# A change to a kernel

A Trainium2 kernel in raw Bass. Each change is traced through the code before it is run; then its result is given, and at the end why.

## The inputs

From the reference program:

~~~python
D_MODEL = 1024
BATCH = 1
SEQ = 256
DEPTH = 1
HEAD_DIM = 64
N_FOX_HEADS = 8
N_DSA_HEADS = 8
N_IDX_HEADS = 4
IDX_DIM = 64
TOPK_MAX = 256
Q_BLOCK = 128
N_BUCKETS = 32
MAX_DISTANCE = 128
D_FF = 4 * D_MODEL
EPS = 1e-6
FOX_W = N_FOX_HEADS * HEAD_DIM
DSA_W = N_DSA_HEADS * HEAD_DIM
SPLIT_SIZES = [
    FOX_W, FOX_W, FOX_W,
    N_FOX_HEADS,
    DSA_W, DSA_W, DSA_W,
    N_IDX_HEADS * IDX_DIM,
    IDX_DIM,
    N_IDX_HEADS,
    D_MODEL, D_MODEL,
]
D_IN = int(sum(SPLIT_SIZES))
SPLIT_POINTS = [int(v) for v in np.cumsum(SPLIT_SIZES)[:-1]]
DEPTH_2 = 2
CHUNK = 64
MEM_LEN = 256
N_A_LAYERS = DEPTH_2 // 2
N_B_LAYERS = DEPTH_2 - N_A_LAYERS
MEM_HEADS = 4
MEM_HEAD_DIM = 64
MEM_W = MEM_HEADS * MEM_HEAD_DIM
MAIN_W = D_MODEL - MEM_W
CONV_W = MAIN_W
CONV_K = 3
DIFF_HEAD_DIM = 64
DIFF_HEADS = MAIN_W // (2 * DIFF_HEAD_DIM)
DIFF_QK = DIFF_HEADS * DIFF_HEAD_DIM
ROPE_DIM = DIFF_HEAD_DIM // 4
ROPE_THETA = 500000.0
D_FF_2 = 4 * D_MODEL
SUBLN_EPS = 1e-5
def setup_inputs(seed=0):
    out = dict(first_inputs(seed))
    for name, value in second_inputs(seed + 1).items():
        if name != "x":
            out[name + "_2"] = value
    return out
def setup_inputs(seed=0):
    import zlib
    import numpy as np
    out = dict(_drawn_inputs(seed))
    spreads = {}
    factors = {'g_norm1': 3.106,
     'b_forget': 4.674,
     'g_norm2': 2.995,
     'norm_mlp_2': 4.221,
     'b_q_norm_2': 8.0,
     'b_lam_2': 3.909,
     'b_subln_2': 8.0,
     'kv_norm_2': 6.675,
     'k_norm_2': 8.0,
     'mem_norm_2': 8.0,
     'mem_q_norm_2': 8.0,
     'mem_k_norm_2': 8.0}
    for name, (base, spread) in spreads.items():
        noise = np.random.default_rng([zlib.crc32(name.encode()), seed]).standard_normal(out[name].shape)
        drawn = base * np.exp(spread * noise) if base else spread * noise
        out[name] = __import__('jax').numpy.asarray(drawn.astype(out[name].dtype))
    for name, factor in factors.items():
        out[name] = (out[name] * factor).astype(out[name].dtype)
    return out
~~~

## The kernel

This version passes the check below. Parts that the changes do not touch are left out, as marked.

~~~python
from contextlib import ExitStack
import numpy as np
import concourse.bass as bass
from concourse import mybir
F32 = mybir.dt.float32
F32R = mybir.dt.float32r
ALU = mybir.AluOpType
ACT = mybir.ActivationFunctionType
AX = mybir.AxisListType
P = 128
T = 256
TT = T // P
D = 1024
KT = D // P
# ... lines 15 to 33 left out
V_C, V_ADA, V_G1, V_G2, V_GF, V_MIX, V_MLP, V_KV, V_MEM = 0, 8, 56, 64, 72, 80, 96, 112, 120
V_CONV, V_SUBLN, V_BQ, V_K, V_MQ, V_MK = 128, 146, 147, 148, 149, 151
V_COLUMNS = 153
RING = 4
# ... lines 38 to 42 left out
ADA_FIRST = 8
def plan_loads():
    order = [("w", 0), ("a", 0), ("w", 1), ("a", 1), ("a", 2), ("w", 2)] + [("a", a) for a in range(3, ADA_FIRST)]
    order += [("w", 3), ("w", 4)]
    a = ADA_FIRST
    for n in range(5, N_UNITS):
        order.append(("w", n))
        if a < ADA_UNITS and n % 5 != 4:
            order.append(("a", a))
            a += 1
    return order
def plan_units(w):
    units = []
    def n_unit(name, src, col, user, pieces=None):
        cols = src.rearrange("(k p) n -> p k n", p=P)
        pieces = pieces or [(0, col, 256)]
        units.append(("N", name, [(at, cols[:, :, c:c + width]) for at, c, width in pieces], user))
    def k_unit(name, src, row, col, user=None):
        rows = src[row:row + 512, col:col + 512].rearrange("(k p) n -> p k n", p=P)
        units.append(("K", name, [(0, rows)], user))
# ... lines 63 to 70 stand in the diff
    for l in range(2):
        n_unit(f"mem{l}.k", w["w_mem_kv"][l], 0, "a")
        n_unit(f"mem{l}.v", w["w_mem_kv"][l], MEM_W, "a")
    w_in = w["w_in"]
    n_unit("idx.k", w_in, 0, "a", [(0, C_KI, 64), (64, C_KI, 128), (192, C_F, 64)])
    n_unit("idx.q", w_in, C_QI, "a")
    for c in (C_QF, C_KF, C_VF):
        n_unit("fox", w_in, c, "a")
        n_unit("fox", w_in, c + 256, "a")
    for i in range(4):
        n_unit("gate.fox", w_in, C_GF + 256 * i, "a")
# ... lines 82 to 94 left out
    for c, user in ((MAIN_W, "a"), (2 * MAIN_W, "v"), (0, "v")):
# ... lines 96 to 123 left out
J_MEM, J_H1, J_FOX, J_DSA, J_MERGED, J_H2, J_MLP0 = 0, 4, 8, 10, 12, 16, 20
J_H4, J_YM0, J_CONV, J_H5, J_MLP1 = 36, 40, 41, 44, 48
J_KV, J_MIX1, J_YM1, J_DIFF, J_H7, J_MLP2 = 64, 68, 72, 73, 76, 80
G_FOX, G_DSA, G_M0, G_M1 = 0, 4, 8, 10
class Count:
    def __init__(self):
        self.n, self.turn, self.per = 0, None, 0
    def up(self, k=1):
# ... lines 132 to 137 left out
        self.turn, self.per, self.entered = turn, per, self.n
# ... lines 139 to 141 left out
        self.turn = None
def host_tables():
    t = np.arange(P)
    ident = np.eye(P, dtype=np.float32)
# ... lines 146 to 149 left out
    consts = np.concatenate([ident, ones, heads2, causal], 1)
    chunks = np.concatenate([chunk, np.zeros((P, P), np.float32), chunk], 1)
    half = 8
# ... lines 153 to 171 left out
    return {"consts": consts, "chunks": chunks, "rope": rope, "buckets": buckets}
def two_blocks(nc, x, mem, w, vectors, tables, out):
    units = plan_units(w)
    assert len(units) == N_UNITS
    loads = plan_loads()
    slot_of, value_of, slot_count = {}, {}, [0] * RING
    for i, (kind, n) in enumerate(loads):
# ... lines 179 to 192 stand in the diff
    power_no = {name: i for i, name in enumerate(POWERS)}
    spread_no = {name: i for i, name in enumerate(SPREAD)}
    root_at, root_columns = {}, 0
    for name in POWERS:
        root_at[name] = root_columns
        root_columns += 2 if name.startswith("sum") else 8
    qk_no = {name: i for i, name in enumerate(QK_NORMS)}
    rope_no = {name: i for i, name in enumerate(ROPES)}
    ctx = ExitStack()
    with ctx:
        def sb(name, shape, dt=F32):
            return ctx.enter_context(nc.sbuf_tensor(name, shape, dt))
        def sem(name):
            return ctx.enter_context(nc.semaphore(name))
        w_raw = sb("w_raw", [P, RING, 2048])
# ... lines 208 to 215 stand in the diff
        qk = sb("qk", [P, 8, T])
        v_tok = sb("v_tok", [P, TT, 512])
        big = sb("big", [P, 16, T])
        head_bias = sb("head_bias", [P, HEADS, 384])
        idx = sb("idx", [P, 384])
        probs = sb("probs", [P, 2, 512])
        probsT = sb("probsT", [P, 2, 512])
        y_tok = sb("y_tok", [P, TT, 512])
        mem_k = sb("mem_k", [P, 2, 2, T])
        mem_v = sb("mem_v", [P, 2, TT, MEM_W])
        consts = sb("consts", [P, 4 * P])
        vec = sb("vec", [P, V_COLUMNS])
        ada = sb("ada", [P, 48])
        gs = sb("gs", [P, 2, KT])
# ... lines 230 to 237 left out
        ident, ones, heads2, causal = (consts[:, i * P:i * P + P] for i in range(4))
# ... lines 239 to 252 left out
        head_ones = heads2.rearrange("p (h d) -> p h d", d=HD)[:, :, 0]
        S_WI, S_MAX, S_NMAX, S_SUM, S_INV, S_DOT, S_LAM, S_NLAM = 8, 16, 20, 24, 32, 36, 38, 40
        S_DMAX, S_DNMAX, S_DSUM, S_DINV, S_OSS, S_ORSTD = 44, 52, 60, 68, 76, 80
        bank = [ctx.enter_context(nc.psum_tensor(f"bank{i}", [P, 512], F32)) for i in range(8)]
        lin, acc, ps_ada, ps_misc = bank[0:2], bank[2:6], bank[6], bank[7]
        SKEW = 384 + 1
        bias_dram = nc.dram_tensor("bias_rows", (HEADS, P * SKEW), F32, kind="Internal").ap()
        raw_full = [sem(f"raw_full{s}") for s in range(RING)]
# ... lines 261 to 267 stand in the diff
        vec_ready, sq_summed = sem("vec_ready"), sem("sq_summed")
        ada_used, ada_copied, ada_vector, ada_scaled, ada_part_sum = (sem(s) for s in (
            "ada_used", "ada_copied", "ada_vector", "ada_scaled", "ada_part_sum"))
        ada_done, ada_ready = sem("ada_done"), sem("ada_ready")
        xt_ready, sq_ready, sq_used, root_ready, spread_full, spread_read = (sem(s) for s in (
            "xt_ready", "sq_ready", "sq_used", "root_ready", "spread_full", "spread_read"))
        qk_normed, rope_cos, rope_done = (sem(s) for s in ("qk_normed", "rope_cos", "rope_done"))
        f_in, f_exp, f_ln, f_ready, sel_ready, f_bc, f_copied, fox_bias = (sem(s) for s in (
            "f_in", "f_exp", "f_ln", "f_ready", "sel_ready", "f_bc", "f_copied", "fox_bias"))
        idx_mm, idx_relu, idx_added, picked, dsa_bias = (sem(s) for s in (
            "idx_mm", "idx_relu", "idx_added", "picked", "dsa_bias"))
        score_mm, score_max, exp_done, turned, turned_copied, y_turned, y_copied = (sem(s) for s in (
            "score_mm", "score_max", "exp_done", "turned", "turned_copied", "y_turned", "y_copied"))
        branch_done, half_done = sem("branch_done"), sem("half_done")
        lam_dots, lam_exp = sem("lam_dots"), sem("lam_exp")
        d_score, d_max, d_exp, mixed, d_turned, d_copied, o_copied, o_sq, o_var, o_rstd, o_scaled = (sem(s) for s in (
            "d_score", "d_max", "d_exp", "mixed", "d_turned", "d_copied", "o_copied", "o_sq", "o_var", "o_rstd", "o_scaled"))
        CAUSAL_BLOCKS, CAUSAL_SPAN = [(0, 0, 0), (1, 0, 128), (1, 1, 256)], [(0, 128), (128, 384)]
# ... lines 286 to 289 left out
        def _(sp):
# ... lines 291 to 296 left out
            def slot_free(kind, n):
# ... lines 298 to 301 left out
                if kind == "w":
                    sp.wait_ge(lo_w, m + 1)
# ... lines 304 to 311 left out
            def load_ada(a):
                slot_free("a", a)
                s = slot_of["a", a]
                cols = w["w_ada"].rearrange("(k p) n -> p k n", p=P)[:, :, 256 * a:256 * a + 256]
                sp.dma_start(w_raw[:, s, :].rearrange("p (k n) -> p k n", k=KT), cols).then_inc(raw_full[s], 16)
# ... lines 317 to 319 left out
            def load_mlp(n0, up, down):
# ... lines 321 to 324 left out
                with sp.Fori(0, MLP_LOOPS) as turn:
                    for k in range(BODY):
                        n = n0 + 6 + k
                        is_up = k % 4 < 2
# ... lines 329 to 331 left out
                        sp.wait_ge(lo_w, free)
                        if is_up:
                            sp.dma_start(slot_view(n, 0, 256), up_cols[:, :, bass.ds(at, 256)])\
                                .then_inc(raw_full[n % RING], 16)
                        else:
                            c0 = 512 * (k % 2)
                            sp.dma_start(w_raw[:, n % RING, :].rearrange("p (j k n) -> p j k n", j=1, k=4),
                                         down_rows[:, bass.ds(at, 1), :, c0:c0 + 512]).then_inc(raw_full[n % RING], 16)
                for n in range(n0 + 30, n0 + 32):
                    load_unit(n)
            sp.dma_start(consts[:, :], tables["consts"]).then_inc(consts_in, 16)
            for half in range(2):
                sp.dma_start(memT[:, 4 * half:4 * half + 4, :], mem[:, 4 * half:4 * half + 4, :]).then_inc(mem_in[half], 16)
            sp.dma_start(vec[:, :], tables["vec"]).then_inc(vec_in, 16)
# ... lines 346 to 376 left out
        @block.tensor
        def _(pe):
            pairs = Count()
            def mm(dst, lhsT, rhs, start, stop):
                return pe.matmul(dst, lhsT, rhs, start=start, stop=stop, skip_group_check=True)
            def into_misc(name):
                if misc_no[name]:
# ... lines 384 to 391 stand in the diff
                banks = banks or [lin[lin_bank[n]]]
                kts, nts = (KT, 2) if units[n][0] == "N" else (4, 4)
                wh = w_hi[:, n % RING, :].rearrange("p (k n) -> p k n", k=kts)
                wl = w_lo[:, n % RING, :].rearrange("p (k n) -> p k n", k=kts)
                order = [(kt, nt) for kt in range(kts) for nt in range(nts)]
                if bank_order:
                    order = [(kt, 2 * b + i) for b in range(nts // 2) for kt in range(kts) for i in range(2)]
                steps = [(kt, nt, i) for kt, nt in order for i in range(3)]
                if job is not None:
                    steps = [(kt, nt, i) for kt, nt in order for i in (0, 2)] + [(kt, nt, 1) for kt, nt in order]
                parts, started = ((wh, hi), (wh, lo), (wl, hi)), set()
                for at, (kt, nt, i) in enumerate(steps):
                    if job is not None and kt % 2 == 0 and nt == 0 and i != 2:
                        pe.wait_ge(fresh_lo if i == 1 else fresh_hi, job + kt // 2 + 1)
                    a, b = parts[i]
                    bank_no = nt // 2
                    last = mm(banks[bank_no][:, (nt % 2) * T:(nt % 2) * T + T], a[:, kt, nt * P:nt * P + P],
                              b[:, first_tile + kt, :], start and bank_no not in started,
                              all(n != nt for _, n, _ in steps[at + 1:]))
                    started.add(bank_no)
                    if bank_order and kt == kts - 1 and nt == 1 and i == 2:
                        last.then_inc(half_done, 1)
                last.then_inc(unit_done, 1)
            def part(n, pair, hi, lo, first=False, last=False, products="hl"):
                wh, wl = (t[:, n % RING, :].rearrange("p (k n) -> p k n", k=KT) for t in (w_hi, w_lo))
# ... lines 417 to 423 left out
                if last:
                    ins.then_inc(unit_done, 1)
            def product_two(n, hi, lo, pairs, early=0):
                start_unit(n, None)
                for at, (pair, job) in enumerate(pairs[:early]):
                    pe.wait_ge(fresh_hi, job + 1)
                    part(n, pair, hi, lo, first=at == 0, products="h")
                for at, (pair, job) in enumerate(pairs[:early]):
                    if at == 0:
                        start_unit(n + 1, None)
                    part(n + 1, pair, hi, lo, first=at == 0, products="h")
                for at, (pair, job) in enumerate(pairs):
                    if at < early:
                        continue
                    pe.wait_ge(fresh_hi, job + 1)
                    for m in range(2):
                        if at == 0 and m == 1:
                            start_unit(n + 1, None)
                        part(n + m, pair, hi, lo, first=at == 0, products="h")
                for m in range(2):
                    for at, (pair, job) in enumerate(pairs):
                        pe.wait_ge(fresh_lo, job + 1)
# ... lines 446 to 451 stand in the diff
                wl = w_lo[:, n % RING, :].rearrange("p (k n) -> p k n", k=KT)
                for kt in range(KT):
                    for tt in range(TT):
                        for i, (a, b) in enumerate(((hi, wh), (lo, wh), (hi, wl))):
                            last = mm(lin[lin_bank[n]][:, tt * T:tt * T + T], a[:, kt, tt * P:tt * P + P], b[:, kt, :],
                                      kt == 0 and tt == 0 and i == 0, kt == KT - 1 and i == 2)
                last.then_inc(unit_done, 1)
            def ada_row_unit(j):
                slot = slot_of["a", 2 * j]
                tiles = w_raw[:, slot, :].rearrange("p (k n) -> p k n", k=KT)
# ... lines 462 to 486 left out
            def spread_sum(s, bank):
                name = f"sum{s}"
                pe.wait_ge(root_ready, power_no[name] + 1)
                if bank is ps_ada:
                    pe.wait_ge(spread_read, spread_no[name])
                for tt in range(TT):
                    at = root_at[name] + tt
                    last = mm(bank[:, tt * P:tt * P + P], root[:, at:at + 1].to_broadcast([P, P]), ident, True, True)
                last.then_inc(spread_full, 1)
            def qk_squares(name, n):
                into_misc("qk." + name)
                pe.wait_ge(evac_a, evac_value[n])
# ... lines 499 to 515 left out
            def rotate(name, src):
                into_misc("rope." + name)
                pe.wait_ge(qk_normed, qk_no["qk." + name] + 1)
                mm(ps_misc[:, :], perm, src, True, True).then_inc(misc_full, 1)
# ... lines 520 to 535 left out
            def attention(name, n_pairs, q_tile, k_tile, values, blocks, span, filler):
                scores(q_tile(0), k_tile(0), span)
                for g in range(n_pairs):
# ... lines 539 to 551 left out
                    for odd in range(2):
                        pe.wait_ge(turned_copied, 2 * G + odd + 1)
                        for tt in range(TT):
                            mine = [(s, c0) for t, s, c0 in blocks if t == tt]
                            for i, (s, c0) in enumerate(mine):
                                at = (2 * odd + tt) * HD
                                last = mm(ps_misc[:, at:at + HD], probsT[:, odd, c0:c0 + P], values(2 * g + odd, s),
                                          i == 0, i == len(mine) - 1)
                    last.then_inc(misc_full, 1)
            def finish_stream(n, hi, lo, s):
                product(n + 2, hi, lo)
                add_squares(s, 0)
                add_squares(s, 1)
                product(n + 3, hi, lo)
# ... lines 566 to 571 stand in the diff
            pe.wait_ge(vec_ready, 1)
            product(0, u_hi, u_lo, job=J_MEM)
            ada_row_unit(0)
            for q in range(4):
                add_squares(1, q)
            product_tok(1, u_hi, u_lo)
            qk_squares("mem0", 0)
            spread_sum(1, acc[3])
# ... lines 580 to 582 left out
            mm(ps_misc[0:HEADS, 0:384], rel[0:33, :], buckets[0:33, :], True, True).then_inc(misc_full, 1)
# ... lines 584 to 593 left out
            for n in range(N_IDX, N_GF):
# ... lines 595 to 603 left out
                if n == 5:
                    into_misc("wi")
                    pe.wait_ge(evac_a, evac_value[4])
# ... lines 607 to 609 left out
                if n == 6:
                    pe.wait_ge(evac_a, evac_value[5])
# ... lines 612 to 631 left out
            pe.wait_ge(evac_a, evac_value[11])
# ... lines 633 to 640 left out
            pe.wait_ge(fresh_ready, J_DSA)
            pe.wait_ge(evac_a, evac_value[N_GD - 1])
            attention("dsa", 4, lambda g: qk[:, g, :], lambda g: qk[:, 4 + g, :],
                      lambda h, s: v_tok[:, s, h * HD:h * HD + HD], CAUSAL_BLOCKS, CAUSAL_SPAN,
                      lambda g: with_ada(N_GD + g, product))
            product(N_BR, u_hi, u_lo, 0, acc[0:2], job=J_FOX)
            product(N_BR + 1, u_hi, u_lo, 0, acc[2:4])
            pe.wait_ge(misc_read, misc_no["dsa3"] + 1)
            to_T(acc[0:2], y_tok, y_turned, lambda q: pe.wait_ge(branch_done, q + 1))
            pe.wait_ge(fresh_ready, J_MERGED)
            product(N_BR + 2, u_hi, u_lo, 4, acc[0:2], job=J_DSA)
            pe.wait_ge(branch_done, 4)
            product(N_BR + 3, u_hi, u_lo, 4, acc[2:4], bank_order=True)
            product_two(N_OUT, h_hi, h_lo, in_order(J_MERGED), early=2)
# ... lines 655 to 670 stand in the diff
                    for k in range(2):
                        up(n0 + 6 + 4 * k, turn)
                        down(n0 + 8 + 4 * k, 1 + k, turn)
                down(n0 + 30, FF_STEPS - 1, last=True)
            pe.wait_ge(fresh_ready, J_H2)
            mlp(N_MLP0, 2, J_H2, J_MLP0)
            into_misc("sum3")
            pe.wait_ge(sq_summed, 1)
            for j in range(2):
                for tt in range(TT):
                    last = mm(ps_misc[:, 2 * j + tt:2 * j + tt + 1], sq_sum[:, j, tt * P:tt * P + P], ones[:, 0:1], True, True)
# ... lines 682 to 761 left out
            pe.wait_ge(fresh_ready, J_YM1 + 1)
            pe.wait_ge(evac_a, evac_value[N_V + 2])
            d_scores(0)
            for h in range(DIFF_HEADS):
# ... lines 766 to 777 left out
                for tt in range(TT):
                    mine = [(s, c0) for t, s, c0 in CAUSAL_BLOCKS if t == tt]
# ... lines 780 to 785 left out
                if h in (1, 2):
                    start_unit(N_O1 + h - 1, None)
                    pe.wait_ge(fresh_lo, J_YM1 + 1)
                    part(N_O1 + h - 1, 3, u_hi, u_lo, first=True)
                if h in (4, 5):
                    pe.wait_ge(fresh_lo, J_DIFF + 1)
                    part(N_O1 + h - 4, 0, u_hi, u_lo)
            pe.wait_ge(fresh_lo, J_DIFF + 2)
# ... lines 794 to 796 left out
            pe.wait_ge(fresh_hi, J_DIFF + 3)
            for m in range(2):
                part(N_O1 + m, 2, u_hi, u_lo, products="h")
            pe.wait_ge(fresh_lo, J_DIFF + 3)
# ... lines 801 to 805 left out
        def _(act):
# ... lines 807 to 816 left out
            def split_w(n, turn=None, late=False):
# ... lines 818 to 822 left out
                if n >= RING:
                    act.wait_ge(unit_done, at(n - RING + 1, BODY))
                act.activation(w_hi[:, n % RING, :], w_raw[:, slot, :], ACT.Copy).then_inc(hi_w, 1)
                if n in ada_after and not late:
                    scale_ada(ada_after[n])
            def split_h(job, hi, tile, turn=None, free=None):
                at = lambda value, per: value if turn is None else turn * per + value
                act.wait_ge(fresh_ready, at(job + 1, 4))
                if free:
                    act.wait_ge(unit_done, at(free, BODY))
                act.activation(flat(hi, tile, tile + 2), fresh[:, job % 2, :], ACT.Copy).then_inc(fresh_hi, 1)
            def evac(n, dst, func=ACT.Copy, scale=1.0):
                act.wait_ge(unit_done, n + 1)
                act.activation(dst, lin[lin_bank[n]][:, :], func, scale=scale).then_inc(evac_a, 1)
            def evac_qk(name, n, dst):
                act.wait_ge(unit_done, n + 1)
# ... lines 839 to 842 left out
                act.activation(probs[:, i % 2, :], lin[lin_bank[n]][:, :], ACT.Square).then_inc(evac_a, 1)
# ... lines 844 to 865 left out
            def copy_turned(name, g, G, width):
                before_me = misc_no[f"{name}{g}"]
                for odd in range(2):
# ... lines 869 to 872 left out
                    act.activation(probsT[:, odd, 0:width], acc[2 + odd][:, 0:width], ACT.Copy).then_inc(turned_copied, 1)
# ... lines 874 to 878 left out
            def copy_ada(i):
                act.wait_ge(ada_used, 2 * i + 2)
                act.activation(ada_row[:, 512 * i:512 * i + 512], ps_ada[0:1, :], ACT.Copy).then_inc(ada_copied, 1)
# ... lines 882 to 903 left out
            act.wait_ge(unit_done, 5)
            act.activation(ki, lin[lin_bank[4]][:, 0:T], ACT.Copy)
            act.activation(f_raw, lin[lin_bank[4]][:, T:2 * T], ACT.Copy).then_inc(evac_a, 1)
# ... lines 907 to 914 left out
            for h in range(IDX_HEADS):
# ... lines 916 to 918 left out
                act.activation(probs[:, h % 2, 0:384], acc[h][:, 0:384], ACT.Relu).then_inc(idx_relu, 1)
# ... lines 920 to 923 left out
            for q in range(4):
                act.wait_ge(f_bc, 4)
                act.activation(head_bias[:, 2 * q:2 * q + 2, 128:384], acc[q][:, :].rearrange("p (h s) -> p h s", h=2),
                               ACT.Copy, scale=-1.0).then_inc(f_copied, 1)
            split_w(12)
            evac(9, flat(qk, 6, 8))
            for n in (10, 11):
                split_w(n + AHEAD)
                act.wait_ge(unit_done, n + 1)
                c0 = 256 * (n - 10)
                act.activation(v_tok[:, :, c0:c0 + 256], lin[lin_bank[n]][:, :].rearrange("p (t c) -> p t c", t=TT),
                               ACT.Copy).then_inc(evac_a, 1)
# ... lines 936 to 951 left out
            for i in range(4, 6):
                n = N_DSA + i
                split_w(n + AHEAD)
                act.wait_ge(unit_done, n + 1)
                c0 = 256 * (i - 4)
                act.activation(v_tok[:, :, c0:c0 + 256], lin[lin_bank[n]][:, :].rearrange("p (t c) -> p t c", t=TT),
                               ACT.Copy).then_inc(evac_a, 1)
# ... lines 959 to 976 left out
            for q in range(4):
                split_h(J_H2 + q, h_hi, 2 * q)
            def mlp(n0, job_u, ahead=AHEAD):
                def up_step(n, step, turn=None, first=0):
                    at = lambda value, per: value if turn is None else turn * per + value
                    job = job_u + 2 * step
                    free = n0 + 6 + 4 * (step - 2) if step >= 2 else None
                    for half in range(2):
                        split_w(n + half + ahead, turn)
                        if half:
# ... lines 987 to 993 stand in the diff
                        if half == 0 and pending is not None:
                            free = n0 + 6 + 4 * (pending - 2) if pending >= 2 else None
                            split_h(job_u + 2 * pending + 1, u_hi, 4 * (pending % 2) + 2, turn, free)
                up_step(n0, 0)
                split_h(job_u + 1, u_hi, 2)
                up_step(n0 + 2, 1)
                down_step(n0 + 4, 0, pending=1)
                with act.Fori(0, MLP_LOOPS) as turn:
                    for k in range(2):
                        up_step(n0 + 6 + 4 * k, 2 + k, turn)
                        down_step(n0 + 8 + 4 * k, 1 + k, turn, pending=2 + k)
# ... lines 1005 to 1057 left out
            def evac_v_unit(i):
                act.wait_ge(unit_done, N_V + i + 1)
                act.activation(diff_v[:, :, 256 * i:256 * i + 256],
                               lin[lin_bank[N_V + i]][:, :].rearrange("p (t c) -> p t c", t=TT), ACT.Copy).then_inc(evac_a, 1)
# ... lines 1062 to 1081 left out
            for h in range(DIFF_HEADS):
# ... lines 1083 to 1085 left out
                act.activation(probsT[:, h % 2, 0:384], ps_ada[:, 0:384], ACT.Copy).then_inc(d_copied, 1)
# ... lines 1087 to 1106 left out
        def _(pool):
            def split_h(job, lo, hi, tile, turn=None):
                pool.wait_ge(fresh_hi, job + 1 if turn is None else turn * 4 + (job + 1))
                pool.tensor_tensor(flat(lo, tile, tile + 2), fresh[:, job % 2, :], flat(hi, tile, tile + 2).bitcast(F32),
                                   ALU.subtract).then_inc(fresh_lo, 1)
# ... lines 1112 to 1125 left out
            def link(ins):
                ins.then_inc(chain_g, 1)
                pool.wait_ge(chain_g, chain.up())
            def ada_unit(a):
# ... lines 1130 to 1135 left out
                pool.tensor_tensor(ada_late[:, a % 2, :], tiles[:, 0, :], tiles[:, 1, :], ALU.add).then_inc(ada_part_sum, 1)
# ... lines 1137 to 1155 left out
            pool.tensor_tensor(head_bias[:, :, 2 * P:3 * P], head_bias[:, :, 2 * P:3 * P], mask, ALU.add).then_inc(fox_bias, 1)
# ... lines 1157 to 1165 left out
            pool.tensor_tensor(head_bias[:, :, P:3 * P], toeplitz, idx[:, P:3 * P].unsqueeze(1).to_broadcast([P, HEADS, 2 * P]),
                               ALU.add).then_inc(dsa_bias, 1)
# ... lines 1168 to 1230 left out
        def _(dve):
            chain, halves = Count(), Count()
            def link(ins):
                ins.then_inc(chain_v, 1)
                dve.wait_ge(chain_v, chain.up())
            def split_w(n, turn=None):
                if n >= N_UNITS:
                    return
                dve.wait_ge(hi_w, n + 1 if turn is None else turn * BODY + (n + 1))
                dve.tensor_tensor(w_lo[:, n % RING, :], w_raw[:, slot_of["w", n], :], w_hi[:, n % RING, :].bitcast(F32),
                                  ALU.subtract).then_inc(lo_w, 1)
            def ada_unit(a):
                slot = slot_of["a", a]
                tiles, part = w_raw[:, slot, :].rearrange("p (k n) -> p k n", k=KT), big[:, 8 + a // 2, :]
# ... lines 1245 to 1254 left out
            def mean_square(name, eps=EPS):
                from_misc(name)
                width, count = (2, D) if name.startswith("sum") else (8, HD)
                dve.tensor_scalar(root[:, root_at[name]:root_at[name] + width], ps_misc[:, 0:width], 1.0 / count, eps,
                                  ALU.mult, ALU.add).then_inc(misc_read, 1)
            def fresh_slot(job):
                if job >= 2:
                    dve.wait_ge(fresh_lo, job - 1)
                return fresh[:, job % 2, :]
            def normed(job, gains, rstd, shift=None, src=xT):
                for q in range(4):
                    dst = fresh_slot(job + q)
                    for i in range(2):
                        k = 2 * q + i
                        last = dve.scalar_tensor_tensor(out=dst[:, i * T:i * T + T], in0=src[:, k, :], scalar=gains[:, k:k + 1],
                                                        in1=rstd[:, 0:T], op0=ALU.mult, op1=ALU.mult)
                    if shift is not None:
                        link(last)
                        for i in range(2):
                            k = 2 * q + i
                            last = dve.tensor_scalar(dst[:, i * T:i * T + T], dst[:, i * T:i * T + T], shift[:, k:k + 1], None,
                                                     ALU.add)
                    last.then_inc(fresh_ready, 1)
# ... lines 1278 to 1284 left out
            def rope_add(name, dst):
# ... lines 1286 to 1292 left out
                dve.tensor_tensor(dst, rope_sin, rope_cosines[:, i % 2, :], ALU.add).then_inc(rope_done, 1)
# ... lines 1294 to 1322 left out
            def y_copy(job, bank_no, y_no):
                dve.wait_ge(y_turned, y_no)
                dve.tensor_copy(fresh_slot(job), acc[bank_no][:, :]).then_inc(fresh_ready, 1)
# ... lines 1326 to 1328 left out
            dve.tensor_scalar(vec[:, V_MQ:V_MQ + 2], vec[:, V_MQ:V_MQ + 2], HD ** -0.5, None, ALU.mult).then_inc(vec_ready, 1)
# ... lines 1330 to 1341 left out
            dve.tensor_copy(bias_row[0:HEADS, :], ps_misc[0:HEADS, 0:384]).then_inc(misc_read, 1)
# ... lines 1343 to 1346 left out
            dve.tensor_tensor(ada[:, 0:16], ps_ada[:, 0:16], vec[:, V_ADA:V_ADA + 16], ALU.add).then_inc(ada_ready, 1)
# ... lines 1348 to 1361 left out
            dve.wait_ge(evac_a, evac_value[4])
# ... lines 1363 to 1374 left out
            dve.tensor_tensor_scan(f_cum[64:64 + HEADS, :], ones[64:64 + HEADS, 0:1].to_broadcast([HEADS, T]), z, 0.0,
                                   ALU.mult, ALU.add).then_inc(f_ready, 1)
# ... lines 1377 to 1413 left out
            def sigmoid(n, tile):
                dve.wait_ge(evac_a, evac_value[n])
# ... lines 1416 to 1437 left out
            for half in range(2):
                split_w(N_BR + half + AHEAD)
                dve.wait_ge(unit_done, N_BR + half + 1)
                for q in (2 * half, 2 * half + 1):
                    gate = flat(big, 2 * q, 2 * q + 2)
                    dve.tensor_tensor(gate, gate, acc[q][:, :], ALU.mult).then_inc(branch_done, 1)
            for q in range(2):
                y_copy(J_DSA + q, q, 2 + q + 1)
            for half in range(2):
                split_w(N_BR + 2 + half + AHEAD)
                if half == 0:
                    dve.wait_ge(unit_done, N_BR + 2 + 1)
                for q in (2 * half, 2 * half + 1):
                    if q == 2:
                        dve.wait_ge(half_done, halves.up())
                    if q == 3:
                        dve.wait_ge(unit_done, N_BR + 3 + 1)
                    gate = flat(big, 8 + 2 * q, 8 + 2 * q + 2)
                    link(dve.tensor_tensor(gate, gate, acc[q][:, :], ALU.mult))
                    dve.tensor_tensor(fresh_slot(J_MERGED + q), gate, flat(big, 2 * q, 2 * q + 2), ALU.add)\
                        .then_inc(fresh_ready, 1)
# ... lines 1459 to 1462 left out
            for i in range(4):
# ... lines 1464 to 1466 left out
                dve.wait_ge(unit_done, n + 1)
                for j in range(2):
                    k = 2 * i + j
                    last = dve.scalar_tensor_tensor(out=xT[:, k, :], in0=lin[lin_bank[n]][:, j * T:j * T + T],
                                                    scalar=ada[:, 16 + k:17 + k], in1=xT[:, k, :], op0=ALU.mult, op1=ALU.add)
                    if j == 0:
                        continue
                    last.then_inc(evac_v, 1)
                dve.drain().then_inc(xt_ready, 1)
# ... lines 1476 to 1491 stand in the diff
                up_step(n0, 0)
                up_step(n0 + 2, 1)
                down_step(n0 + 4)
                with dve.Fori(0, MLP_LOOPS) as turn:
                    for k in range(2):
                        up_step(n0 + 6 + 4 * k, 2 + k, turn)
                        down_step(n0 + 8 + 4 * k, turn)
                down_step(n0 + 30)
                for q in range(4):
                    if q % 2 == 0:
                        dve.wait_ge(half_done, halves.up())
                    else:
                        dve.wait_ge(unit_done, n0 + 30 + q // 2 + 1)
                    if gate is None:
                        pair = flat(xT, 2 * q, 2 * q + 2)
                        dve.tensor_tensor(pair, acc[q][:, :], pair, ALU.add).then_inc(xt_ready, 1)
# ... lines 1508 to 1514 left out
            for q in range(4):
# ... lines 1516 to 1518 left out
                for half in range(2):
                    cols = slice(half * T, half * T + T)
# ... lines 1521 to 1534 left out
            dve.tensor_scalar(root[:, at + 2:at + 4], ps_misc[:, 2:4], 1.0 / D, None, ALU.mult).then_inc(misc_read, 1)
            dve.wait_ge(spread_full, spread_no["sum4"] + 1)
            for q in range(4):
# ... lines 1538 to 1542 left out
                dst = fresh_slot(J_H4 + q)
# ... lines 1544 to 1549 left out
                last.then_inc(fresh_ready, 1)
            dve.wait_ge(fresh_ready, J_H4 + 4)
# ... lines 1552 to 1558 left out
            def conv(i):
                n = N_CONV + 3 + i
                dve.wait_ge(unit_done, n + 1)
                dve.wait_ge(evac_a, evac_value[N_CONV + i])
                c = flat(big, 2 * i, 2 * i + 2)
                dve.tensor_tensor(c, c, lin[lin_bank[n]][:, :], ALU.mult).then_inc(evac_v, 1)
                dve.wait_ge(evac_v, evac_value[n])
# ... lines 1566 to 1583 left out
            for i in range(3):
                n = N_CONV + 6 + i
                split_w(n + AHEAD)
                dve.wait_ge(unit_done, n + 1)
                dst = fresh_slot(J_CONV + i)
                dve.tensor_tensor(dst, flat(big, 6 + 2 * i, 8 + 2 * i), lin[lin_bank[n]][:, :], ALU.mult).then_inc(evac_v, 1)
                dve.drain().then_inc(fresh_ready, 1)
            def residual(n0, splits):
                for i in range(4):
                    n = n0 + i
                    if i in splits and i < 3:
                        split_w(n + AHEAD)
                    dve.wait_ge(unit_done, n + 1)
                    pair = flat(xT, 2 * i, 2 * i + 2)
                    dve.tensor_tensor(pair, lin[lin_bank[n]][:, :], pair, ALU.add).then_inc(evac_v, 1)
                    dve.drain().then_inc(xt_ready, 1)
                if 3 in splits:
                    split_w(n0 + 3 + AHEAD)
# ... lines 1602 to 1608 stand in the diff
            dve.wait_ge(spread_full, spread_no["sum6"] + 1)
            normed(J_KV, vec[:, V_KV:V_KV + 8], ps_ada)
            normed(J_MIX1, vec[:, V_MIX + 8:V_MIX + 16], ps_ada)
            rstd_read()
            dve.wait_ge(late_in, 48)
            split_w(N_K + AHEAD)
            dve.tensor_tensor_reduce(lam_in[:, 0, :], lam_in[:, 0, :], lam_in[:, 1, :], 1.0, 0.0, ALU.mult, ALU.add,
                                     stat[:, S_DOT:S_DOT + 1])
            dve.tensor_tensor_reduce(lam_in[:, 2, :], lam_in[:, 2, :], lam_in[:, 3, :], 1.0, 0.0, ALU.mult, ALU.add,
# ... lines 1618 to 1692 left out
            def o_mean(h):
                dve.wait_ge(o_sq, h + 1)
                at = 2 * (h % 2)
                dve.tensor_scalar(stat[:, S_ORSTD + at:S_ORSTD + at + 2], stat[:, S_OSS + at:S_OSS + at + 2], 1.0 / (2 * HD),
                                  SUBLN_EPS, ALU.mult, ALU.add).then_inc(o_var, 1)
# ... lines 1698 to 1704 left out
            def o_take(h):
                job = J_DIFF + h // 2
                from_misc(f"oT{h}")
                dst = fresh_slot(job)[:, (h % 2) * T:(h % 2) * T + T]
                dve.tensor_scalar(dst, ps_misc[:, 0:T], vec[:, V_SUBLN:V_SUBLN + 1], None, ALU.mult).then_inc(misc_read, 1)
                if h % 2:
                    dve.drain().then_inc(fresh_ready, 1)
# ... lines 1712 to 1722 left out
                if h >= 1:
                    o_scale(h - 1)
                o_copy(h)
            o_mean(DIFF_HEADS - 1)
            o_take(DIFF_HEADS - 2)
            o_scale(DIFF_HEADS - 1)
            o_take(DIFF_HEADS - 1)
# ... lines 1730 to 1736 stand in the diff
            "w_out": "w_out", "w_mlp1": "w_mlp1", "w_mlp2": "w_mlp2", "a_w_in": "a_w_in_2", "b_w_q": "b_w_q_2",
            "w_kv": "w_kv_2", "w_mem_kv": "w_mem_kv_2", "w_o": "w_o_2", "w_up": "w_up_2", "w_down": "w_down_2"}
_VECTORS = {"rel_bias": "rel_bias", "b_forget": "b_forget", "b_lam": "b_lam_2"}
_COLUMNS = ("c", "b_ada", "g_norm1", "g_norm2", "g_final", "norm_mix_2", "norm_mlp_2", "kv_norm_2", "mem_norm_2",
            "a_conv_2", "b_subln_2")
_HEAD_COLUMNS = ("b_q_norm_2", "k_norm_2", "mem_q_norm_2", "mem_k_norm_2")
def kernel(**inputs):
    import numpy as _np
# ... lines 1745 to 1767 left out
~~~

## The check

Each version is built for the chip and then run in the instruction-level simulator with its race detector on. The run must end, and the outputs must be finite and agree with the reference within bounds. A version can fail by a data race, a semaphore race, a deadlock, NaN or inf, wrong values, a read of memory that it has not written, or a refusal by the build. The simulator fills memory that was never written with NaN and refuses most reads of bytes that still belong to an earlier tile.

## Change 1, to the kernel above

~~~diff
--- before.py
+++ after.py
@@ -63,8 +63,8 @@
     def mlp(name, up, down):
         for j in range(FF_STEPS + 1):
             if j < FF_STEPS:
-                n_unit(f"{name}.up", up, 512 * j, "a")
-                n_unit(f"{name}.up", up, 512 * j + 256, "a")
+                n_unit(f"{name}.up", up, 512 * j, "v")
+                n_unit(f"{name}.up", up, 512 * j + 256, "v")
             if j >= 1:
                 k_unit(f"{name}.down", down, 512 * (j - 1), 0)
                 k_unit(f"{name}.down", down, 512 * (j - 1), 512)
@@ -179,14 +179,25 @@
         slot_count[i % RING] += 16 * (len(units[n][2]) if kind == "w" else 1)
         slot_of[kind, n], value_of[kind, n] = i % RING, slot_count[i % RING]
     assert all(slot_of["w", n] == n % RING for n in range(N_MLP0, N_UNITS))
-    lin_bank, before, evac_value = [], [], []
-    emptied, order = {"a": 0, "v": 0}, []
-    for n, (_, _, _, user) in enumerate(units):
-        lin_bank.append(len(order) % 2 if user else None)
-        before.append(order[-2] if user and len(order) >= 2 else None)
+    lin_bank, up_banks, ups_before, before, evac_value = [], {}, {}, [], []
+    emptied, order, ups, last_of = {"a": 0, "v": 0}, 0, 0, {}
+    for n, (_, name, _, user) in enumerate(units):
+        is_up = name.endswith(".up")
+        if is_up:
+            up_banks[n], ups_before[n], ups = (0, 1) if ups % 2 == 0 else (6, 7), ups, ups + 1
+        lin_bank.append(order % 2 if user and not is_up else None)
+        mine = up_banks[n] if is_up else (lin_bank[n],) if user else ()
+        owed = {}
+        for b in mine:
+            if b in last_of:
+                who, value = last_of[b]
+                owed[who] = max(owed.get(who, 0), value)
+        before.append(sorted(owed.items()))
         if user:
             emptied[user] += 1
-            order.append((user, emptied[user]))
+            order += not is_up
+            for b in mine:
+                last_of[b] = (user, emptied[user])
         evac_value.append(emptied[user] if user else None)
     misc_no = {name: i for i, name in enumerate(MISC)}
     misc_no["sum4"] = misc_no["sum3"]
@@ -208,8 +219,8 @@
         w_hi = sb("w_hi", [P, RING, 2048], F32R)
         w_lo = sb("w_lo", [P, RING, 2048], F32R)
         xT = sb("xT", [P, KT, T])
-        h_hi = sb("h_hi", [P, KT, T], F32R)
-        h_lo = sb("h_lo", [P, KT, T], F32R)
+        h_parts = sb("h_parts", [P, 2, KT, T], F32R)
+        h_hi, h_lo = h_parts[:, 0], h_parts[:, 1]
         u_hi = sb("u_hi", [P, KT, T], F32R)
         u_lo = sb("u_lo", [P, KT, T], F32R)
         fresh = sb("fresh", [P, 2, 512])
@@ -261,7 +272,8 @@
         consts_in, vec_in, x_in, small_in = (sem(s) for s in ("consts_in", "vec_in", "x_in", "small_in"))
         mem_in = [sem(f"mem_in{i}") for i in range(2)]
         bias_out, bias_in, late_in, y_out = (sem(s) for s in ("bias_out", "bias_in", "late_in", "y_out"))
-        hi_w, lo_w, unit_done, evac_a, evac_v = (sem(s) for s in ("hi_w", "lo_w", "unit_done", "evac_a", "evac_v"))
+        hi_w, lo_w, unit_done, evac_a, evac_v, up_half = (sem(s) for s in (
+            "hi_w", "lo_w", "unit_done", "evac_a", "evac_v", "up_half"))
         fresh_ready, fresh_hi, fresh_lo = sem("fresh_ready"), sem("fresh_hi"), sem("fresh_lo")
         chain_v, chain_a, chain_g = sem("chain_v"), sem("chain_a"), sem("chain_g")
         misc_full, misc_read = sem("misc_full"), sem("misc_read")
@@ -384,8 +396,7 @@
                     pe.wait_ge(misc_read, misc_no[name])
             def start_unit(n, turn):
                 pe.wait_ge(lo_w, n + 1 if turn is None else turn * BODY + (n + 1))
-                if before[n]:
-                    user, value = before[n]
+                for user, value in before[n]:
                     pe.wait_ge(evac_a if user == "a" else evac_v, value if turn is None else turn * 4 + value)
             def product(n, hi, lo, first_tile=0, banks=None, start=True, turn=None, bank_order=False, job=None):
                 start_unit(n, turn)
@@ -446,6 +457,36 @@
                         part(n + m, pair, hi, lo, last=at == 3, products="l")
             def in_order(job):
                 return [(pair, job + pair) for pair in range(4)]
+            def up_product(n, turn=None):
+                start_unit(n, turn)
+                wh, wl = (t[:, n % RING, :].rearrange("p (k n) -> p k n", k=KT) for t in (w_hi, w_lo))
+                for kt in range(KT):
+                    for nt in range(2):
+                        dst, cols = bank[up_banks[n][nt]], slice(nt * P, nt * P + P)
+                        mm(dst[:, :].rearrange("p (s t) -> p s t", s=2), wh[:, kt, cols], h_parts[:, :, kt, :], kt == 0, False)
+                        last = mm(dst[:, 0:T], wl[:, kt, cols], h_hi[:, kt, :], False, kt == KT - 1)
+                last.then_inc(unit_done, 1)
+            def up_first_two(n, job):
+                for m in range(2):
+                    start_unit(n + m, None)
+                for kt in range(KT):
+                    if kt % 2 == 0:
+                        pe.wait_ge(fresh_hi, job + kt // 2 + 1)
+                    for m in range(2):
+                        wh, wl = (t[:, (n + m) % RING, :].rearrange("p (k n) -> p k n", k=KT) for t in (w_hi, w_lo))
+                        for nt in range(2):
+                            dst, cols = bank[up_banks[n + m][nt]], slice(nt * P, nt * P + P)
+                            mm(dst[:, 0:T], wh[:, kt, cols], h_hi[:, kt, :], kt == 0, False)
+                            mm(dst[:, 0:T], wl[:, kt, cols], h_hi[:, kt, :], False, kt == KT - 1)
+                for m in range(2):
+                    wh = w_hi[:, (n + m) % RING, :].rearrange("p (k n) -> p k n", k=KT)
+                    for kt in range(KT):
+                        if kt % 2 == 0:
+                            pe.wait_ge(fresh_lo, job + kt // 2 + 1)
+                        for nt in range(2):
+                            dst, cols = bank[up_banks[n + m][nt]], slice(nt * P, nt * P + P)
+                            last = mm(dst[:, T:2 * T], wh[:, kt, cols], h_lo[:, kt, :], False, kt == KT - 1)
+                    last.then_inc(unit_done, 1)
             def product_tok(n, hi, lo):
                 start_unit(n, None)
                 wh = w_hi[:, n % RING, :].rearrange("p (k n) -> p k n", k=KT)
@@ -566,6 +607,8 @@
                 add_squares(s, 2)
                 add_squares(s, 3)
             pe.wait_ge(consts_in, 16)
+            for b in (ps_ada, ps_misc):
+                mm(b[:, :], ident, consts[:, :], True, True)
             for q in range(4):
                 add_squares(0, q)
             spread_sum(0, acc[0])
@@ -655,16 +698,16 @@
             finish_stream(N_OUT, h_hi, h_lo, 2)
             def mlp(n0, s, job_h, job_u):
                 def up(n, turn=None):
-                    product(n, h_hi, h_lo, turn=turn)
-                    product(n + 1, h_hi, h_lo, turn=turn)
+                    up_product(n, turn)
+                    up_product(n + 1, turn)
                 def down(n, step, turn=None, last=False):
                     ready = job_u + 2 * step + 2
                     pe.wait_ge(fresh_lo, ready if turn is None else turn * 4 + ready)
                     for half in range(2):
                         product(n + half, u_hi, u_lo, 4 * (step % 2), acc[2 * half:2 * half + 2], start=step == 0,
                                 turn=turn, bank_order=last)
-                spread_sum(s, ps_ada)
-                product_two(n0, h_hi, h_lo, in_order(job_h))
+                spread_sum(s, acc[0])
+                up_first_two(n0, job_h)
                 up(n0 + 2)
                 down(n0 + 4, 0)
                 with pe.Fori(0, MLP_LOOPS) as turn:
@@ -987,7 +1030,9 @@
                             split_h(job, u_hi, 4 * (step % 2), turn, free)
                         act.wait_ge(unit_done, at(n + half + 1, BODY))
                         act.wait_ge(fresh_lo, at(job + half - 1, 4))
-                        act.activation(fresh[:, half, :], lin[half][:, :], ACT.Relu).then_inc(evac_a, 1)
+                        for i, b in enumerate(up_banks[n + half]):
+                            last = act.activation(fresh[:, half, i * T:i * T + T], bank[b][:, T:2 * T], ACT.Copy)
+                        last.then_inc(up_half, 1)
                 def down_step(n, step, turn=None, pending=None):
                     for half in range(2):
                         split_w(n + half + ahead, turn)
@@ -1476,16 +1521,21 @@
             split_w(N_OUT + 3 + AHEAD)
             mean_square("sum2")
             dve.wait_ge(spread_full, spread_no["sum2"] + 1)
-            normed(J_H2, gs[:, 1, :], ps_ada, ada[:, 24:32])
+            normed(J_H2, gs[:, 1, :], acc[0], ada[:, 24:32])
             rstd_read()
             def mlp(n0, job_u, gate=None, ahead=AHEAD):
                 def up_step(n, step, turn=None):
                     at = lambda value, per: value if turn is None else turn * per + value
                     for half in range(2):
                         split_w(n + half + ahead, turn)
-                        dve.wait_ge(evac_a, at(evac_value[n + half], 4))
-                        dve.tensor_tensor(fresh[:, half, :], fresh[:, half, :], fresh[:, half, :], ALU.mult)\
-                            .then_inc(fresh_ready, 1)
+                        dve.wait_ge(up_half, at(ups_before[n + half] + 1, 4))
+                        for i, b in enumerate(up_banks[n + half]):
+                            part = fresh[:, half, i * T:i * T + T]
+                            last = dve.tensor_tensor(part, bank[b][:, 0:T], part, ALU.add)
+                        last.then_inc(evac_v, 1)
+                        dve.wait_ge(evac_v, at(evac_value[n + half], 4))
+                        dst = fresh[:, half, :]
+                        dve.scalar_tensor_tensor(out=dst, in0=dst, scalar=0.0, in1=dst, op0=ALU.max, op1=ALU.mult)                            .then_inc(fresh_ready, 1)
                 def down_step(n, turn=None):
                     for half in range(2):
                         split_w(n + half + ahead, turn)
@@ -1602,7 +1652,7 @@
             residual(N_O0, (0, 1, 2, 3))
             mean_square("sum5")
             dve.wait_ge(spread_full, spread_no["sum5"] + 1)
-            normed(J_H5, vec[:, V_MLP:V_MLP + 8], ps_ada)
+            normed(J_H5, vec[:, V_MLP:V_MLP + 8], acc[0])
             rstd_read()
             mlp(N_MLP1, J_MLP1)
             mean_square("sum6")
@@ -1730,7 +1780,7 @@
             residual(N_O1, (1, 2))
             mean_square("sum7")
             dve.wait_ge(spread_full, spread_no["sum7"] + 1)
-            normed(J_H7, vec[:, V_MLP + 8:V_MLP + 16], ps_ada)
+            normed(J_H7, vec[:, V_MLP + 8:V_MLP + 16], acc[0])
             rstd_read()
             mlp(N_MLP2, J_MLP2, ahead=AHEAD - 1)
 _WEIGHTS = {"w_ada": "w_ada", "w_in": "w_in", "w_branch_fox": "w_branch_fox", "w_branch_dsa": "w_branch_dsa",
~~~

### Trace

1. Hunks in order.
 - `plan_units`: the ".up" units change user from "a" to "v".
 - Bookkeeping: up units get `up_banks` (0,1) or (6,7) and no `lin_bank`. `before` becomes a list per unit, with one entry for each engine that last emptied its banks, and `ups_before` is new.
 - `h_parts` [P,2,KT,T] replaces `h_hi` and `h_lo`, which become views of it.
 - Semaphore `up_half` is new, and `start_unit` loops over `before[n]`.
 - `up_product` and `up_first_two` are new.
 - An early matmul fills `ps_ada` and `ps_misc` (banks 6, 7).
 - `mlp` on PE uses the new functions, and `spread_sum` goes to `acc[0]` (bank 2).
 - ACT `up_step` copies PSUM columns T:2T into `fresh` and increments `up_half`.
 - DVE `up_step` adds columns 0:T, increments `evac_v`, then squares.
 - Three `normed` calls read `acc[0]`.

2. Bank parity. Each MLP has 16 up units: n0 to n0+3, then four in each of three trips. `ups` is therefore even at every MLP start, so n0 gets (0,1) and n0+1 gets (6,7). Each trip holds four ups, so the pattern repeats across turns. `order += not is_up` drops 16 units per MLP from the alternation, an even number, so every later `lin_bank` keeps its old value. `lin_bank` is None for ups. The printed `product` calls on downs pass `banks`, and the ups no longer use `product`.

3. Loop waits. Number the ups of one MLP 0 to 15. Up 4 (n0+6) reuses (0,1), last emptied by up 2, so `before` holds ("v", base+3). In turn 1 the same body is up 8, whose predecessor up 6 has value base+7, and `turn * 4 + value` gives base+3+4. In the last trip up 12 follows up 10: base+3+8 = base+11. Body ups owe only "v" entries, so scaling by 4 is right. DVE raises `evac_v` four times per trip, which matches.

4. Entry to MLP0. `before[n0]` covers banks 0 and 1, last emptied by the N_OUT units through `evac_v`. Banks 6 and 7 have no `last_of` entry for n0+1. Can PE write bank 7 while DVE still reads it? `mean_square("sum2")` reads `ps_misc`; `spread_sum` then waits `root_ready, power_no[name] + 1`, a root made from that result, before `up_first_two`. For bank 6, the first write follows `pe.wait_ge(fresh_hi, job + kt // 2 + 1)`, so DVE has reached `normed`. The old code wrote `ps_ada` at this same point after `root_ready` and a wait on earlier spread reads. Those spreads are consumed by DVE before `mean_square` on the same queue, so `root_ready` covers them.

5. Bank 2 for the spread. Who still reads `acc[0]` when `spread_sum(s, acc[0])` writes? In MLP0 the branch code on DVE read it before `fresh_ready` J_MERGED, which N_OUT consumed. For sum5 and sum7, attention results feed the residual products that produce the root. The next writer is `down(n0 + 4, 0)`, behind `fresh_lo >= job_u + 2`; those jobs come after `normed` on DVE. During `normed` PE touches only 0, 1, 6 and 7. Closed.

6. Accumulation bits. `up_product` at kt 0 starts with all 512 columns, moving operand `h_parts[:, :, kt, :]` of 2×256, then adds `wl`·hi on 0:T. So 0:T holds wh·hi + wl·hi and T:2T holds wh·lo. In `up_first_two` the start covers only 0:T; the Trainium skill's PSUM page states that a starting matmul clears bits of the whole 2 KiB bank, so the later lo matmuls overwrite at kt 0 and add afterwards. Only one start per bank occurs. Columns T:2T never get stop=True; that page says this flag has no observable effect, and `mm` passes `skip_group_check=True`.

7. ACT against DVE on one bank. ACT waits `unit_done`, makes two copies from T:2T and increments on the second. DVE waits `at(ups_before[n + half] + 1, 4)`: 1 for up 0, 5 for up 4, 9 in the next trip. ACT increments once per up, so the counts agree. The skill describes the ScalarE queue as strict FIFO, and the code already uses this shape: `act.activation(ki, ...)` without an increment, then `f_raw` with one. DVE therefore reads after both ACT reads, and PE reuses the bank only after `evac_v`, which follows both DVE adds.

8. The `fresh` slot. ACT writes half h after `fresh_lo >= job + half - 1`, so job-2 has been consumed by both splits. DVE adds in place, then `dve.wait_ge(evac_v, at(evac_value[n + half], 4))` covers the same-engine read-after-write that the VectorE page warns of. The final operation is max(x,0)·x, the square of relu. Each add has one PSUM input and SBUF output, within the one-PSUM-input rule.

9. Deadlock. Could waiting for n0 and n0+1 together at the head of `up_first_two` block? Their splits need ring slots freed by units n0-4 and n0-3, already done. DVE splits ahead before any `up_half` wait. Unit n0 reports before n0+1, which is what ACT's half 0 needs. PE's lo products need only Pool splits of J_H2 jobs, which ACT issues before its `mlp`. No cycle.

10. Exit. The last ups are n0+26 and n0+27. `down(n0+30, FF_STEPS - 1)` waits `fresh_lo` for their jobs, hence for their DVE reads, so `into_misc("sum3")` and later `ps_ada` spreads write drained banks. Later lin units owe "v" through `last_of`.

11. Smaller items. The early matmul moves 512 fp32 columns of `consts` after `consts_in` 16; PE is its only neighbour on those banks. `h_parts` takes the same bytes as before. The views are sliced like other views in the code. Inside `spread_sum` the parameter `bank` shadows the list only locally. The joined line with `.then_inc` is valid Python. `rstd_read()` remains, so `spread_read` counts stand. Other uses of `before` in omitted lines are not visible.

12. No fault found. The riskiest access is the up product into `ps_misc` and `ps_ada`, closed on entry by `root_ready` and `fresh_hi` and on reuse by `evac_v`. The remaining doubt lies in omitted lines that may use banks 6 and 7. The forecast is a pass.

Verdict before the run: it passes the check (chance of passing: 83 in 100).

### Result

The version passed the check. It also gave the right result on a Trainium2 chip.

## Why change 1 passed

A near version failed with a data race:

~~~text
PsumBankConflict: PSUM bank conflict (core 0): PE WRITE(bank6) and the earlier DVE READ(bank6) both use PSUM bank 6, partitions 0-31, and nothing orders them: the earlier instruction is DVE instruction #316 and engine PE is only synchronized with DVE instructions through #314.
[cut]
~~~

From that version to this one:

~~~diff
--- before.py
+++ after.py
@@ -1522,5 +1522,5 @@
             mean_square("sum2")
             dve.wait_ge(spread_full, spread_no["sum2"] + 1)
-            normed(J_H2, gs[:, 1, :], ps_ada, ada[:, 24:32])
+            normed(J_H2, gs[:, 1, :], acc[0], ada[:, 24:32])
             rstd_read()
             def mlp(n0, job_u, gate=None, ahead=AHEAD):
~~~

The easiest place to break is the `normed` call before the first MLP. It releases its four jobs one at a time, and `up_first_two` starts writing after only the first: `pe.wait_ge(fresh_hi, job + kt // 2 + 1)`. At `kt` 0 PE writes the banks of both units, including bank 6 (`ps_ada`) through `up_banks[n + m]`, while DVE is still reading `rstd` for the later quarters.

What keeps this right is `normed(J_H2, gs[:, 1, :], acc[0], ada[:, 24:32])`. The scale sits in bank 2, where `spread_sum(s, acc[0])` puts it, and `up_first_two` writes only banks 0, 1, 6 and 7. Bank 2 is next written by `down(n0 + 4, 0)`, behind `pe.wait_ge(fresh_lo, ...)` for jobs that DVE produces after `normed`.

The near version differs only in passing `ps_ada` to that call. Its message names a DVE read and a PE write on bank 6, with PE synchronised through #314 and the read at #316. That matches a later `normed` read, although the mapping of ids to lines is likely, not printed. It would also have read a scale that `spread_sum` no longer put there; the values were not run.

The rule is the PSUM page's: two engines on one bank and quadrant need ordering, and the chip does not arbitrate.

The trace in hindsight. The forecast was right. Step 5 decided it: `normed` reads bank 2 while PE touches only 0, 1, 6 and 7, and the next writer of bank 2 waits on later jobs. Step 4's remark that DVE "has reached `normed`" is true but would not protect a bank still being read.

Step 6 is false in "Columns T:2T never get stop=True": in `up_first_two` the lo matmul passes `kt == KT - 1` as stop on `T:2 * T`; only `up_product` never does. Step 9 is loose in "Pool splits of J_H2 jobs, which ACT issues": ACT issues the hi splits that raise `fresh_hi`, and Pool issues the lo splits after them, so its finding of no cycle stands.

Step 7 takes the order of two ACT reads from strict FIFO, a queue fact. The run shows the checker accepts it, and the chip gave the right result. Step 5's sum5 and sum7 cases rest on left-out lines, as does the doubt over banks 6 and 7; the pass settles both for the checker.

To carry over. When matmul outputs move into a PSUM bank that also held a broadcast operand, check that every consumer of that operand was moved too, and that the first matmul's wait covers its last read and not only its first.
